# A change to a kernel

A Trainium2 kernel in Tile. Each change is traced through the code before it is run; then its result is given, and at the end why.

## The inputs

From the reference program:

~~~python
D_MODEL = 1024
BATCH = 1
SEQ = 256
DEPTH = 2
CHUNK = 64
Q_BLOCK = 128
SSD_HEADS = 16
SSD_HEAD_DIM = 64
SSD_INNER = SSD_HEADS * SSD_HEAD_DIM
SSD_GROUPS = 2
SSD_STATE = 128
SSD_CONV = 4
SSD_CONV_DIM = SSD_INNER + 2 * SSD_GROUPS * SSD_STATE
SB_HEADS = 8
SB_HEAD_DIM = 64
SB_WIDTH = SB_HEADS * SB_HEAD_DIM
MLA_HEADS = 8
MLA_Q_RANK = 256
MLA_KV_RANK = 128
MLA_NOPE = 64
MLA_ROPE = 32
MLA_V = 64
ROPE_THETA = 10000.0
FOX_HEADS = 8
FOX_HEAD_DIM = 64
FOX_WIDTH = FOX_HEADS * FOX_HEAD_DIM
EVEN_IN = SSD_INNER + SSD_CONV_DIM + SSD_HEADS + 3 * SB_WIDTH
EVEN_OUT = SSD_INNER + SB_WIDTH
ODD_IN = MLA_Q_RANK + MLA_KV_RANK + MLA_ROPE + 3 * FOX_WIDTH + FOX_HEADS
ODD_OUT = MLA_HEADS * MLA_V + FOX_WIDTH
MOE_GROUPS = 4
MOE_EXPERTS_PER_GROUP = 4
MOE_EXPERTS = MOE_GROUPS * MOE_EXPERTS_PER_GROUP
MOE_TOP_K = 2
MOE_FF = 256
DEEPNORM_ALPHA = (2.0 * DEPTH) ** 0.25
DEEPNORM_BETA = (8.0 * DEPTH) ** -0.25
LN_EPS = 1e-5
RMS_EPS = 1e-6
N_EVEN = (DEPTH + 1) // 2
def setup_inputs(seed=0):
    out = dict(first_inputs(seed))
    for name, value in second_inputs(seed + 1).items():
        if name != "x":
            out[name + "_2"] = value
    return out
def setup_inputs(seed=0):
    import zlib
    import numpy as np
    out = dict(_drawn_inputs(seed))
    spreads = {}
    factors = {'ev_d_skip': 6.202,
     'ev_norm_g': 2.96,
     'od_q_norm_g': 8.0,
     'od_kv_norm_g': 8.0,
     'moe_b_group': 8.0,
     'moe_b_expert': 4.306,
     'l1_da_q_norm_2': 3.183,
     'l1_da_k_norm_2': 3.714,
     'l1_da_lambda_q1_2': 2.964,
     'l1_da_lambda_q2_2': 3.185,
     'l1_da_subln_2': 3.279,
     'l1_moe_norm_2': 3.969}
    for name, (base, spread) in spreads.items():
        noise = np.random.default_rng([zlib.crc32(name.encode()), seed]).standard_normal(out[name].shape)
        drawn = base * np.exp(spread * noise) if base else spread * noise
        out[name] = __import__('jax').numpy.asarray(drawn.astype(out[name].dtype))
    for name, factor in factors.items():
        out[name] = (out[name] * factor).astype(out[name].dtype)
    return out
~~~

## The kernel

This version passes the check below. Parts that the changes do not touch are left out, as marked.

~~~python
import math
from contextlib import ExitStack, contextmanager, nullcontext
import numpy as np
import concourse.bass as bass
import concourse.tile as tile
from concourse import mybir
from concourse.bass import ds
from concourse._compat import with_exitstack
F32 = mybir.dt.float32
F32R = mybir.dt.float32r
BF = mybir.dt.bfloat16
I32 = mybir.dt.int32
AF = mybir.ActivationFunctionType
OP = mybir.AluOpType
AX = mybir.AxisListType
P = 128
D = 1024
S = 256
ALPHA = 4.0 ** 0.25
NEG = -1e30
CAP1 = 64
CAP2 = 128
SMALL = 5
SEQ = (0, 5, 1, 2, 6, 3, 4, 7)
LAMBDA_INIT = 0.8 - 0.6 * math.exp(-0.3)
WBUFS = dict(raw=5, wx=7)
PBUFS = dict(acc=3, tp=2, ms=2, av=1)
SPLIT = 2
AHEAD = 100
FA, FB = 0, 4
W1, WG, W2 = 20, 0, 16
FC, FD = 4, 7
DTC = 3
W0, FH = 8, 2
WP, WQ = 0, 2
H1, H2 = 0, 1
MID = 0
HB = 2
W3 = 8
XL = 1
PRE = "t4/t2/t1/t0"
ORDER = "ACDF"
BUFS = {
    "even": dict(t8=3, t4=7, t2=6, t1=2, t0=2, tz=16),
    "odd": dict(t8=4, t4=5, t2=5, t1=2, t0=6, tz=16),
    "moe1": dict(t8=3, t4=3, t2=5, t1=3, t0=4, tz=16, hz=4, beside=1),
    "sg": dict(t8=6, t4=2, t2=4, t1=1, t0=3, tz=8),
    "ffn": dict(t8=7, t4=0, t2=4, t1=1, t0=1, tz=16),
    "diff": dict(t8=0, t4=7, t2=8, t1=4, t0=8, tz=24, hd=8, acc=3, av=1),
    "moe2": dict(t8=1, t4=0, t2=5, t1=3, t0=4, tz=16, hh=7, hl=7, more=2, beside=1),
}
def two_pi_pieces():
    rest, pieces = 2.0 * math.pi, []
    for _ in range(3):
        e = math.floor(math.log2(rest))
        q = 2.0 ** (e - 7)
        piece = math.floor(rest / q) * q
        pieces.append(piece)
        rest -= piece
    pieces.append(float(np.float32(rest)))
    return pieces
class Fused:
    def __init__(self, ctx, tc, A):
        self.tc, self.nc, self.A = tc, tc.nc, A
        self.cp = ctx.enter_context(tc.tile_pool(name="consts", bufs=1))
        self.xp = ctx.enter_context(tc.tile_pool(name="xs", bufs=2))
        self.pp = ctx.enter_context(tc.tile_pool(name="psum", bufs=1, space=bass.MemoryType.PSUM))
        self.wp = ctx.enter_context(tc.tile_pool(name="weights", bufs=1))
        self.hp = ctx.enter_context(tc.tile_pool(name="inputs", bufs=1))
# ... lines 70 to 76 left out
    def phase(self, name):
        self.bufs = {**WBUFS, **PBUFS, **BUFS[name]}
        with self.tc.tile_pool(name=self.name(name), bufs=1, reuse_waits="tile") as self.ap:
            for tag in PRE.split("/") if PRE and name == "moe1" else ():
                self.T([P, {"t0": 128, "t1": 256, "t2": 512, "t4": 1024, "tz": 32}[tag]], tag=tag)
            yield
    def X(self):
        return self.xp.tile([P, 2, D], F32, name=self.name("x"), tag="x")
    def name(self, s="t"):
        self.n += 1
        return f"{s}_{self.n}"
    def T(self, shape, dtype=F32, tag=None, name=None):
        size = int(np.prod(shape[1:])) * (2 if dtype == BF else 4)
        if tag is None:
            tag = next(t for t, b in (("tz", 128), ("t0", 512), ("t1", 1024), ("t2", 2048), ("t4", 4096), ("t8", 8192)) if size <= b)
        return self.ap.tile(shape, dtype, name=self.name(tag), tag=tag, bufs=self.bufs[tag])
    def HL(self, shape, dtype=F32R):
        return self.hp.tile(shape, dtype, name=self.name("hl"), tag="hl", bufs=2)
    def PS(self, shape, tag, dtype=F32):
        return self.pp.tile(shape, dtype, name=self.name(tag), tag=tag, bufs=PBUFS[tag])
    def C(self, shape, dtype=F32):
        n = self.name("c")
        return self.cp.tile(shape, dtype, name=n, tag=n)
    def selector(self, h):
        return self.picks[:, h:h + 1].to_broadcast([96, P])
    def rows(self, src, n, width):
        nc = self.nc
        out, rest = self.T([96, width], BF), self.T([n, width])
        nc.vector.memset(out, 0.0)
        nc.vector.tensor_copy(out[0:n], src)
        self.tt(rest, src, out[0:n], OP.subtract)
        nc.vector.tensor_copy(out[32:32 + n], rest)
        self.tt(rest, rest, out[32:32 + n], OP.subtract)
        nc.vector.tensor_copy(out[64:64 + n], rest)
        return out
    def act(self, out, in_, func=AF.Copy, **kw):
        return self.nc.scalar.activation(out, in_, func, **kw)
    def tt(self, out, a, b, op):
        return self.nc.vector.tensor_tensor(out, a, b, op=op)
    def ts(self, out, a, s1, s2, op0, op1=None):
        if op1 is None:
            self.nc.vector.tensor_scalar(out, a, s1, s2, op0=op0)
        else:
            self.nc.vector.tensor_scalar(out, a, s1, s2, op0=op0, op1=op1)
    def stt(self, out, a, s, b, op0, op1, **kw):
        return self.nc.vector.scalar_tensor_tensor(out, a, s, b, op0=op0, op1=op1, **kw)
    def mm(self, out, lhsT, rhs, start, stop, **kw):
        return self.nc.tensor.matmul(out, lhsT, rhs, start=start, stop=stop, **kw)
    def mm3(self, out, h, l, wh, wl, start, stop):
        self.mm(out, h, wh, start, False)
        self.mm(out, h, wl, False, False)
        self.mm(out, l, wh, False, stop)
    def awake(self, ps, n):
        for _ in range(n):
            self.mm(ps, self.ident_bf, self.ident_bf[:, None, :].to_broadcast([P, 4, P]), True, True)
    def small_dma(self, out, in_):
        self.nc.gpsimd.dma_start(out, in_)
    def constants(self):
        nc, A = self.nc, self.A
        tmp = ExitStack()
        tp = tmp.enter_context(self.tc.tile_pool(name="setup", bufs=1))
        jp = tp.tile([P, P], I32, name="jp")
# ... lines 139 to 169 left out
        slots = tp.tile([P, P], F32, name="slots")
        ji = tp.tile([P, P], I32, name="ji")
# ... lines 172 to 175 left out
        self.before = {}
        for n in (4, 8):
            ij = tp.tile([P, n, n], I32, name=f"ij{n}")
# ... lines 179 to 186 left out
        nc, A = self.nc, self.A
        def row(ap, n):
            t = self.C([P, n])
            nc.sync.dma_start(t, ap.partition_broadcast(P))
            return t
# ... lines 192 to 202 left out
        rows, at = self.T([64, P]), 0
# ... lines 204 to 211 left out
        def turn():
            ps = self.PS([P, 64], "tp")
            self.nc.tensor.transpose(ps, rows, self.ident[0:64, 0:64])
            self.nc.vector.tensor_copy(cols, ps)
        return turn
    def gcol(self, n, k):
        i, c = self.col[n]
        return self.cols[i][:, c + k:c + k + 1]
    def halved(self, m, n):
        wx = self.wp.tile([P, 2, m, n], F32R, name=self.name("wx"), tag="wx", bufs=WBUFS["wx"])
        return wx[:, 0], wx[:, 1]
    def whole(self, *shape):
        more = self.bufs.get("more", 0)
        n, self.wholes = sum(WBUFS.values()) + more, self.wholes + 1
        if self.wholes % n < WBUFS["raw"]:
            tag = "raw"
        else:
            tag = "more" if self.wholes % n < WBUFS["raw"] + more else "wx"
        return self.piece("whole", [P, *shape], tag)
    def piece(self, name, shape, tag):
        if tag == "more":
            return self.ap.tile(shape, F32, name=self.name(name), tag=tag, bufs=self.bufs[tag])
        return self.wp.tile(shape, F32, name=self.name(name), tag=tag, bufs=WBUFS[tag])
    def slab(self, src, k, n):
        nc = self.nc
        self.raws += 1
        at = self.raws % (WBUFS["raw"] + self.bufs.get("more", 0))
        raw = self.piece("raw", [P, k, n], "raw" if at < WBUFS["raw"] else "more")
        nc.sync.dma_start(raw, src)
        m = k // SPLIT if k % SPLIT == 0 else k
        hs, ls = [], []
        for a in range(0, k, m):
            h, l = self.halved(m, n)
            hold = self.holds.pop(0) if self.holds else None
            with self.tc.issue_after(hold.ins) if hold else nullcontext():
                nc.scalar.copy(h, raw[:, a:a + m])
            fence = self.fences.pop(0) if self.fences else None
            with self.tc.issue_after(fence.ins) if fence else nullcontext():
                self.tt(l, raw[:, a:a + m], h.bitcast(F32), OP.subtract)
            hs += [h[:, i] for i in range(m)]
            ls += [l[:, i] for i in range(m)]
        return hs, ls
    def lone(self, src, k, n):
        raw = self.T([P, k, n], tag="t4")
        self.nc.sync.dma_start(raw, src)
        h, l = (self.T([P, k, n], F32R, tag="t4") for _ in range(2))
        self.split(h, l, raw)
        return [h[:, i] for i in range(k)], [l[:, i] for i in range(k)]
    def kslab(self, w, k0, nk, c0, n):
        return self.slab(w[k0 * P:(k0 + nk) * P, c0:c0 + n].rearrange("(k p) c -> p k c", p=P), nk, n)
    def split(self, h, l, src, scale=None):
        if scale is None:
            self.upper_part = self.nc.scalar.copy(h, src)
            return self.tt(l, src, h.bitcast(F32), OP.subtract)
        else:
            self.upper_part = self.act(h, src, AF.Copy, scale=scale)
            return self.stt(l, src, scale, h.bitcast(F32), OP.mult, OP.subtract)
    def transpose_split(self, x, nkb, gain=None, tag=None, early=False):
        if early:
            h, l = (self.HL([P, nkb, S]) for _ in range(2))
        else:
            h, l = (self.T([P, nkb, S], F32R, tag=tag) for _ in range(2))
        for t in range(2):
            with self.tc.high_priority(AHEAD) if t == 0 and early else nullcontext():
                self.transpose_tokens(x, t, h, l, nkb, gain)
        return h, l
    def transpose_tokens(self, x, t, h, l, nkb, gain):
        s = slice(t * P, (t + 1) * P)
        for k in range(0, nkb, 4):
            n = min(4, nkb - k)
            ps = self.PS([P, 4, P], "tp")
            for a in range(n):
                self.moved = self.nc.tensor.transpose(ps[:, a], x[:, t, (k + a) * P:(k + a + 1) * P], self.ident)
            if gain is None:
                self.turned = self.split(h[:, k:k + n, s], l[:, k:k + n, s], ps[:, 0:n])
            else:
                for a in range(n):
                    self.turned = self.split(h[:, k + a, s], l[:, k + a, s], ps[:, a], self.gcol(gain, 0 if gain == "subln" else k + a))
    def blocks(self, h, l):
        return [(h[:, k], l[:, k]) for k in range(h.shape[1])]
    def gemm_x(self, xs, w, c0, n, evac, tag="acc", late=0):
        pieces = [(hl[a:a + 4], k0 + a) for hl, k0 in xs for a in range(0, len(hl), 4)]
        ps = [self.PS([P, n], tag) for _ in range(2)]
        def part(t, i, wh, wl):
            hl = pieces[i][0]
            s = slice(t * P, (t + 1) * P)
            for k, (h, l) in enumerate(hl):
                self.mm3(ps[t], h[:, s], l[:, s], wh[k], wl[k], i == 0 and k == 0, i == len(pieces) - 1 and k == len(hl) - 1)
        held = []
        for i, (hl, k0) in enumerate(pieces):
            held.append((i, *self.kslab(w, k0, len(hl), c0, n)))
            if i < len(pieces) - late:
                for t in range(2):
                    part(t, *held[-1])
                held.pop()
        for t in range(2):
            for piece in held:
                part(t, *piece)
            evac(t, ps[t])
    def gemm_w(self, h, l, nkb, w, c0, n, evac, tag="acc"):
        wh, wl = self.kslab(w, 0, nkb, c0, n)
        ps = self.PS([P, n // P, S], tag)
        for b in range(n // P):
            for k in range(nkb):
                s = slice(b * P, (b + 1) * P)
                self.mm(ps[:, b], wh[k][:, s], h[:, k], k == 0, False)
                self.mm(ps[:, b], wl[k][:, s], h[:, k], False, False)
                self.mm(ps[:, b], wh[k][:, s], l[:, k], False, k == nkb - 1)
        evac(ps)
    def rstd(self, var, eps, scale, n=2):
        v = self.T([P, n])
        self.ts(v, var, scale, eps, OP.mult, OP.add)
        r = self.T([P, n])
        self.nc.gpsimd.tensor_tensor(r, v, self.rsq[:, 0:n], op=OP.pow)
        return r
    def rstd_log(self, var, eps, scale, shape):
        v, r, u, o = (self.T(shape) for _ in range(4))
        self.ts(v, var, scale, eps, OP.mult, OP.add)
        self.act(r, v, AF.Ln)
        self.act(r, r, AF.Exp, scale=-0.5)
        self.stt(u, r, -0.5, v, OP.mult, OP.mult)
        self.tt(u, u, r, OP.mult)
        self.stt(o, u, 1.5, r, OP.add, OP.mult)
        return o
    def rms_scale(self, x, width, eps, scratch=None):
        ss = self.T([P, 2])
        for t in range(2):
            junk = self.T([P, width]) if scratch is None else scratch[:, t]
            self.act(junk, x[:, t], AF.Square, accum_out=ss[:, t:t + 1])
        return self.rstd(ss, eps, 1.0 / width)
    def norm_rows(self, n, layer):
        rows = self.T([P, 2, D])
        for i, a in enumerate("gb"):
            self.small_dma(rows[:, i], self.A[f"{n}_{a}"][layer].partition_broadcast(P))
        return rows
    def layer_norm(self, r, rows):
        nc = self.nc
        grow, brow = rows[:, 0], rows[:, 1]
        for t in range(2):
            st, mv = self.T([P, 2, 6]), self.T([P, 2])
            for c in range(2):
                nc.vector.bn_stats(st[:, c], r[:, t, c * 512:(c + 1) * 512])
            nc.vector.bn_aggr(mv, st)
            rs = self.rstd(mv[:, 1:2], 1e-5, 1.0, 1)
            half = [slice(c * 512, (c + 1) * 512) for c in range(2)]
            for c in half:
                self.stt(r[:, t, c], r[:, t, c], mv[:, 0:1], grow[:, c], OP.subtract, OP.mult)
            for c in half:
                last = self.stt(r[:, t, c], r[:, t, c], rs, brow[:, c], OP.mult, OP.add)
        self.fences = [None] * 2 + [last] * 4
        return r
    def exp_and_log(self):
        self.tc.keep_in_program_order(self.nc.scalar.preload_act_table_set("natural_log_exp_and_others"))
    def softplus(self, x, n, out):
        a, e, w, l = (self.T([P, n]) for _ in range(4))
        self.ts(a, x, -1.0, None, OP.mult)
        self.tt(a, a, x, OP.max)
        self.act(e, a, AF.Exp, scale=-1.0)
        self.act(l, e, AF.Ln, bias=1.0)
        self.ts(w, e, 1.0, None, OP.add)
        d, q = self.T([P, n]), self.T([P, n])
        self.ts(d, w, 1.0, None, OP.subtract)
        self.ts(q, d, 1e-30, None, OP.max)
        self.nc.vector.reciprocal(q, q)
        self.tt(q, q, e, OP.mult)
        self.tt(l, l, q, OP.mult)
        self.stt(d, d, 0.0, e, OP.is_equal, OP.mult)
        self.tt(l, l, d, OP.add)
        self.stt(out, x, 0.0, l, OP.max, OP.add)
    def even_mixer(self, x):
        nc, A = self.nc, self.A
        w = A["ev_w_in"][0]
        turn = self.columns(nc.scalar, (("conv_w", A["ev_conv_w"][0].rearrange("j c -> (j c)")), ("conv_b", A["ev_conv_b"][0])))
        h, l = self.transpose_split(x, 8, early=True)
        self.fences, self.holds = [self.turned] * FH, [self.upper_part] * FH
        with self.tc.issue_after(self.moved.ins):
            self.awake(self.PS([P, 512], "av"), W0)
        xsT = self.T([P, 8, S])
        bcT = self.T([P, 4, S])
        out = [xsT[:, b] if b < 8 else bcT[:, b - 8] for b in range(12)]
        def convolve(c):
            def conv(ps):
                if c == 0:
                    turn()
                for a in range(2):
                    b, t = 2 * c + a, out[2 * c + a]
                    self.upper_part = self.act(t, ps[:, a], AF.Identity, scale=self.gcol("conv_w", 36 + b), bias=self.gcol("conv_b", b))
                    for j in range(3):
                        o = 3 - j
                        self.turned = self.stt(t[:, o:], ps[:, a, 0:S - o], self.gcol("conv_w", 12 * j + b), t[:, o:], OP.mult, OP.add)
            self.gemm_w(h, l, 8, w, 1024 + 256 * c, 256, conv)
        for c in range(DTC):
# ... lines 404 to 407 left out
        raw = self.T([P, 2, 16])
# ... lines 409 to 555 left out
    def out_proj(self, xs, w, x, r, alpha):
        for c in range(2):
            s = slice(512 * c, 512 * c + 512)
            self.gemm_x(xs, w, 512 * c, 512,
                        lambda t, ps: self.stt(r[:, t, s], x[:, t, s], alpha, ps, OP.mult, OP.add), late=2 * c)
    def ranks(self, rank, lg, sets, n):
        nc = self.nc
        shape = [P, sets, n, n]
        gt, ge = self.T(shape), self.T(shape)
        other, own = lg[:, :, None, :].to_broadcast(shape), lg[:, :, :, None].to_broadcast(shape)
        self.tt(gt, other, own, OP.is_gt)
        self.tt(ge, other, own, OP.is_ge)
        flat = [P, sets, n * n]
        mask = self.before[n].rearrange("p i j -> p (i j)")[:, None, :].to_broadcast(flat)
        nc.vector.copy_predicated(gt.rearrange("p s i j -> p s (i j)"), mask, ge.rearrange("p s i j -> p s (i j)"))
        nc.vector.tensor_reduce(rank, gt, AX.X, OP.add)
    def narrow(self, *ws, queue=None):
        n, at = sum(w.shape[1] for w in ws), 0
        raw, wc = self.C([P, 8, n]), self.C([P, 8, 2 * n], F32R)
        for w in ws:
            (queue or self.nc.gpsimd).dma_start(raw[:, :, at:at + w.shape[1]], w.rearrange("(k p) c -> p k c", p=P))
            at += w.shape[1]
        return raw, wc
    def small_proj(self, h, l, wc, out, bias=None):
        raw, wc = wc
# ... lines 581 to 596 left out
    def columns_of(self, *ws):
        n, at = sum(w.shape[1] for w in ws), 0
        wc = self.C([P, 8, n])
        for w in ws:
            self.nc.sync.dma_start(wc[:, :, at:at + w.shape[1]], w.rearrange("(k p) c -> p k c", p=P))
            at += w.shape[1]
        return wc
    def logits(self, x, w, choose, bias=None, parts=True):
        th, tl = (self.T([P, 2, D], F32R) if parts else None for _ in range(2))
        n = w.shape[2]
        out, xT = self.T([P, 2, n]), self.HL([P, 8, S], F32)
        def half(t, c):
            if parts:
                self.split(th[:, t, c:c + 512], tl[:, t, c:c + 512], x[:, t, c:c + 512])
# ... lines 611 to 630 left out
    def places(self, chosen, ne, counts=False):
        ps = self.PS([P, 2 + counts, ne], "ms")
        self.mm(ps[:, 0], self.ordered_bf, chosen[:, 0], True, True)
        self.mm(ps[:, 1], self.ones_bf, chosen[:, 0], True, False)
        self.placed = self.mm(ps[:, 1], self.ordered_bf, chosen[:, 1], False, True)
        if counts:
            self.mm(ps[:, 2], self.ones_bf, chosen[:, 0], True, False)
            self.placed = self.mm(ps[:, 2], self.ones_bf, chosen[:, 1], False, True)
        return ps
    def beyond(self, pos, gate, cap, ne):
        nc = self.nc
        over = self.T([P, 2, ne])
        limit = 1000.0 + cap - 0.5 if cap else 0.0
        self.stt(over, pos, limit, gate, OP.is_ge, OP.mult)
        far = self.T([P, 1])
        nc.vector.tensor_reduce(far, pos, AX.XY, OP.max)
        pf = self.PS([1, P], "ms")
        nc.tensor.transpose(pf, far, self.ident)
        cnt = self.T([1, 1])
        nc.vector.tensor_reduce(cnt, pf, AX.X, OP.max)
        ci = self.T([1, 1], I32)
        self.ts(ci, cnt, 0.5 - limit, 0.0, OP.add, OP.max)
        return over, ci
    def moe1(self, x, layer):
        nc, A = self.nc, self.A
        r = self.X()
        E = 16
        rank, gsel, chosen = self.T([P, 2, 5, 4]), self.T([P, 2, 4]), self.T([P, 2, 4, 4], BF)
        def choose(t, lg):
            self.ranks(rank[:, t], lg.rearrange("p (s i) -> p s i", i=4), 5, 4)
            self.ts(gsel[:, t], rank[:, t, 0], 0.5, None, OP.is_lt)
            self.stt(chosen[:, t], rank[:, t, 1:5], 1.5, gsel[:, t, :, None].to_broadcast([P, 4, 4]), OP.is_lt, OP.mult)
# ... lines 663 to 668 left out
        def one_hot(q, pos):
            return self.tt(oh[:, :, q:q + 4], self.slots_k[:, None, None, 0:CAP1].to_broadcast([P, 2, 4, CAP1]),
                           pos[:, :, q:q + 4, None].to_broadcast([P, 2, 4, CAP1]), OP.is_equal)
        one_hot(0, found)
        nc.vector.tensor_copy(pos, found)
        psr = [self.PS([P, 512], a) for a in ("acc", "acc", "acc", "av")]
# ... lines 675 to 679 left out
        order = ExitStack()
        order.enter_context(self.tc.manual_schedule(engines={mybir.EngineType.PE}))
        xgs = {}
        def gather(q, k):
            if k == 0:
                xgs[q] = self.HL([P, 8, 4, CAP1], F32)
            ps = self.PS([P, 4, CAP1], "ms" if q == 0 and k % 2 else "tp")
            for i, p in enumerate((th, tl)):
                for t in range(2):
                    self.mm(ps, p[:, t, k * P:(k + 1) * P], oh[:, t, 4 * q:4 * q + 4], i == 0 and t == 0, i == 1 and t == 1)
            if k % 2:
                nc.vector.tensor_copy(xgs[q][:, k], ps)
            else:
                nc.scalar.copy(xgs[q][:, k], ps)
        ohp = oh.rearrange("p t (q j) c -> p t q (j c)", j=2)
        beside = self.T([P, 2, P + 2 * E], F32R, tag="beside")
        def turn(p):
            ps = self.PS([P, 2, P + 2 * E], "tp")
            for t in range(2):
                self.mm(ps[:, t], ohp[:, t, p], beside[:, t], True, True)
            gcol = self.T([P, 1])
            for j in range(2):
                r = slice(64 * j, 64 * j + 64)
                nc.vector.tensor_reduce(gcol[r], ps[r, :, P + 2 * p + j::E], AX.XY, OP.add)
            oht = self.T([P, 2, P], F32R)
            nc.scalar.copy(oht, ps[:, :, 0:P])
            return gcol, oht.rearrange("p t c -> p (t c)")
        def up(p, a, ps):
            ws = []
            for j in range(2):
                w = self.whole(4, 2, 256)
                for i, n in enumerate(("moe_w_gate", "moe_w_up")):
                    nc.sync.dma_start(w[:, :, i], A[n][layer, 2 * p + j, 512 * a:512 * a + 512].rearrange("(k p) c -> p k c", p=P))
                ws.append(w)
            for k in range(4):
                for j in range(2):
                    self.mm(ps[64 * j:64 * j + 64], xgs[p // 2][:, 4 * a + k, 2 * (p % 2) + j], ws[j][:, k],
                            a == 0 and k == 0, a == 1 and k == 3)
        def product(ps):
            hid = self.T([P, 256])
            self.act(hid, ps[:, 0], AF.Silu)
            self.tt(hid, hid, ps[:, 1], OP.mult)
            return hid
        def fold(hid):
            ps, hs = self.PS([P, 2, P], "tp"), self.T([P, 2, P])
            for f in range(2):
                nc.tensor.transpose(ps[:, f], hid[:, f * P:(f + 1) * P], self.ident)
            nc.scalar.copy(hs, ps)
            return hs
        def down(p, hs, gcol):
            ws, parts = [], []
            for j in range(2):
                ws.append(self.whole(2, D))
                nc.sync.dma_start(ws[j], A["moe_w_down"][layer, 2 * p + j].rearrange("(k p) c -> p k c", p=P))
            for c in range(2):
                ps = self.PS([P, 512], "tp")
                for f in range(2):
                    for j in range(2):
                        r = slice(64 * j, 64 * j + 64)
                        self.mm(ps[r], hs[:, f, r], ws[j][:, f, 512 * c:512 * c + 512], f == 0, f == 1)
                yh, yl = self.T([P, 512], F32R), self.T([P, 512], F32R)
                self.split(yh, yl, ps, gcol)
                parts.append((yh, yl))
            return parts
        def scatter(p, oht, parts):
            for t in range(2):
                o = oht[:, t * P:(t + 1) * P]
                for c, (yh, yl) in enumerate(parts):
                    self.mm(psr[2 * t + c], o, yh, p == 0, False)
                    self.mm(psr[2 * t + c], o, yl, False, p == E // 2 - 1)
        for k in range(8):
            gather(0, k)
        one_hot(4, pos)
        mx, ex = self.T([P, 10, 1]), self.T([P, 10, 4])
        nc.vector.tensor_reduce(mx, sets, AX.X, OP.max)
        self.tt(ex, sets, mx.to_broadcast([P, 10, 4]), OP.subtract)
        self.act(ex, ex, AF.Exp)
        ev = ex.rearrange("p (t s) i -> p t s i", t=2)
        two = self.T([P, 2, 4, 4])
        for t in range(2):
            self.stt(two[:, t], rank[:, t, 1:5], 1.5, ev[:, t, 1:5], OP.is_lt, OP.mult)
        den, gs = self.T([P, 2, 4]), self.T([P, 2, 1])
        nc.vector.tensor_reduce(den, two, AX.X, OP.add)
# ... lines 763 to 768 left out
        gate = gate.rearrange("p t g i -> p t (g i)")
        nc.scalar.copy(beside[:, :, 0:P], self.ident[:, None, :].to_broadcast([P, 2, P]))
        self.split(beside[:, :, P:P + E], beside[:, :, P + E:], gate)
        one_hot(8, pos)
        one_hot(12, pos)
        hid, later = None, None
        for p in range(E // 2 + 1):
            more = p < E // 2
            ahead = iter([(p // 2 + 1, 4 * (p % 2) + k) for k in range(4)] if p < 6 else [])
            def some(at):
                for _ in range(ORDER.count(at) if at else 4):
                    for i in ahead:
                        gather(*i)
                        break
# ... lines 783 to 786 left out
            if p:
                hs = fold(hid)
            if later:
                scatter(*later)
                later = None
                some("B")
            if more:
                back = turn(p)
                some("C")
                up(p, 1, psu)
                some("D")
                hid = product(psu)
            if p:
                later = (p - 1, given[1], down(p - 1, hs, given[0]))
            some("")
            given = back
            if p == 1:
                over, cnt = self.beyond(pos, gate, CAP1, E)
            if p == 6:
                rows = self.norm_rows("ln2", layer)
        scatter(*later)
        order.close()
        for t in range(2):
            for c in range(2):
                s = slice(512 * c, 512 * c + 512)
                self.stt(r[:, t, s], x[:, t, s], ALPHA, psr[2 * t + c], OP.mult, OP.add)
        with self.overflow(self.lone, cnt, lambda: self.transpose_split(x, 8, early=True), over, r, E, 256, A["moe_w_gate"][layer], A["moe_w_up"][layer], A["moe_w_down"][layer]):
            pass
        return self.layer_norm(r, rows)
    @contextmanager
    def overflow(self, load, cnt, inputs, over, r, ne, ff, wg, wu, wd):
        nc, tc = self.nc, self.tc
        n = nc.values_load(cnt, min_val=0, max_val=S)
        with tc.If(n > 0):
            hT, lT = inputs()
            with tc.For_i(0, ne) as e:
                g = self.T([P, 2])
                for t in range(2):
                    nc.vector.tensor_copy(g[:, t:t + 1], over[:, t, ds(e, 1)])
                with tc.For_i(0, ff // P) as c:
                    pair = []
                    for w in (wg, wu):
                        src = w[ds(e, 1), :, ds(c * P, P)].rearrange("o (k p) c -> p (o k) c", p=P)
                        h, l = load(src, 8, P)
                        ps = self.PS([P, S], "ms")
                        for k in range(8):
                            self.mm(ps, h[k], hT[:, k], k == 0, False)
                            self.mm(ps, l[k], hT[:, k], False, False)
                            self.mm(ps, h[k], lT[:, k], False, k == 7)
                        pair.append(ps)
                    hid = self.T([P, S])
                    self.act(hid, pair[0], AF.Silu)
                    self.tt(hid, hid, pair[1], OP.mult)
                    hh, hl = self.T([P, S], F32R), self.T([P, S], F32R)
                    self.split(hh, hl, hid)
                    h, l = load(wd[ds(e, 1), ds(c * P, P), :].rearrange("o p d -> p o d"), 1, D)
                    for t in range(2):
                        for a in range(2):
                            s = slice(512 * a, 512 * a + 512)
                            ps = self.PS([P, 512], "tp")
                            self.mm3(ps, hh[:, t * P:(t + 1) * P], hl[:, t * P:(t + 1) * P], h[0][:, s], l[0][:, s], True, True)
                            self.stt(r[:, t, s], ps, g[:, t:t + 1], r[:, t, s], OP.mult, OP.add)
            yield
    def masked(self, ps, n, mask, stop=False):
        return self.mm(ps[:, :, n - P:n], self.ident_bf, mask[:, None, :].to_broadcast([P, 2, P]), True, stop, skip_group_check=True)
    def more(self, ps, lhsT, rhs, stop=False):
        return self.mm(ps, lhsT, rhs, False, stop, skip_group_check=True)
    def softmax(self, ps, nh, ns, scale):
        nc = self.nc
        mx = self.T([P, nh])
        nc.vector.tensor_reduce(mx, ps, AX.X, OP.max)
        self.ts(mx, mx, -scale, None, OP.mult)
        e, s = self.T([P, nh, ns]), self.T([P, nh])
        for i in range(nh):
            self.act(e[:, i], ps[:, i], AF.Exp, scale=scale, bias=mx[:, i:i + 1], accum_out=s[:, i:i + 1])
        nc.vector.reciprocal(s, s)
        return e, s
    def probs_T(self, p0, p1):
        ps = self.PS([P, 384], "tp")
        self.nc.tensor.transpose(ps[:, 0:128], p0, self.ident)
        self.nc.tensor.transpose(ps[:, 128:256], p1[:, 0:128], self.ident)
        self.nc.tensor.transpose(ps[:, 256:384], p1[:, 128:256], self.ident)
        pT = self.T([P, 384])
        self.nc.scalar.copy(pT, ps)
        return pT
    def rope(self, x1, x2, cos, sin, shape):
        a, b, c, d = (self.T(shape) for _ in range(4))
        self.tt(a, x1, cos, OP.mult)
        self.tt(b, x2, sin, OP.mult)
        self.tt(c, x2, cos, OP.mult)
        self.tt(d, x1, sin, OP.mult)
        self.tt(x1, a, b, OP.subtract)
        self.tt(x2, c, d, OP.add)
    def odd_mixer(self, x):
        nc, A = self.nc, self.A
        w = A["od_w_in"][0]
        h, l = self.transpose_split(x, 8, early=True)
        cs = self.T([P, 2, 2, 16])
        self.small_dma(cs, A["mla_rope"].rearrange("(t p) i c -> p t i c", p=P))
# ... lines 886 to 917 left out
            def kv(t, ps, c=c):
                p = ps.rearrange("p (h d) -> p h d", d=P)
                nc.scalar.copy(km[:, t, 4 * c:4 * c + 4, 0:64], p[:, :, 0:64])
                nc.vector.tensor_copy(vm[:, t, 4 * c:4 * c + 4], p[:, :, 64:128])
# ... lines 922 to 935 left out
        def mla_score(sets):
            for ps, t, n, pair in sets:
                self.masked(ps, n, self.chunk_bf)
            for ps, t, n, pair in sets:
                for j, hd in enumerate(pair):
                    self.more(ps[:, j], qT[0:96, hd, t * P:(t + 1) * P], kT[0:96, hd, 0:n], j == 1)
        def fox_score(sets):
            for ps, t, n, pair in sets:
                self.masked(ps, n, self.causal_bf)
                for j, hd in enumerate(pair):
                    last = self.more(ps[:, j], self.selector(hd), nfh[:, 0:n])
            with self.tc.issue_after(last.ins):
                for j in range(2):
                    for ps, t, n, pair in sets:
                        hd = pair[j]
                        r = slice(64 * (hd % 2), 64 * (hd % 2) + 64)
                        self.more(ps[:, j], fq[r, hd // 2, t * P:(t + 1) * P], fk[r, hd // 2, 0:n], j == 1)
        def attend(sets, score, scale, v, o):
            pT = {}
            steps = [(t, n, pair) for t, n in ((0, P), (1, S)) for pair in sets]
# ... lines 956 to 985 left out
    def token_scale(self, x):
        nc = self.nc
        ms = self.T([P, 2])
        for t in range(2):
            st, mv = (self.hp.tile(z, F32, name=self.name("st"), tag=f"st{len(z)}", bufs=2) for z in ([P, 2, 6], [P, 2]))
            for c in range(2):
                nc.vector.bn_stats(st[:, c], x[:, t, c * 512:(c + 1) * 512])
            nc.vector.bn_aggr(mv, st)
            self.stt(ms[:, t:t + 1], mv[:, 0:1], mv[:, 0:1], mv[:, 1:2], OP.mult, OP.add)
        return self.rstd(ms, 1e-6, 1.0)
    def token_row(self, col):
        ps = self.PS([P, S], "ms")
        for t in range(2):
            self.mm(ps[:, t * P:(t + 1) * P], col[:, t:t + 1].to_broadcast([P, P]), self.ident, True, True)
        row = self.T([P, S])
        self.nc.scalar.copy(row, ps)
        return row[:, None, :].to_broadcast([P, 2, S])
    def normed(self, x):
        y, rs = self.T([P, 2, D]), self.token_scale(x)
        for t in range(2):
            self.ts(y[:, t], x[:, t], rs[:, t:t + 1], None, OP.mult)
        return y
    def spatial_mixer(self, x):
        nc, A = self.nc, self.A
# ... lines 1010 to 1030 left out
            def ev(t, ps, c=c):
                s = slice(512 * c, 512 * c + 512)
                self.act(v[t][:, s], ps, AF.Gelu_apprx_tanh, scale=rx[:, t:t + 1])
                junk = self.T([P, 512])
                self.act(junk, v[t][:, s], AF.Square, accum_out=ss[:, t, c:c + 1])
# ... lines 1036 to 1062 left out
    def dense_ffn(self, x):
        A = self.A
# ... lines 1065 to 1084 left out
        nc, A = self.nc, self.A
# ... lines 1086 to 1110 left out
        self.act(cos, ang, AF.Sin, scale=0.5)
# ... lines 1112 to 1122 left out
    def diff_attention(self, x):
        nc, A = self.nc, self.A
# ... lines 1125 to 1134 left out
            def ev(t, ps):
                p = ps.rearrange("p (h d) -> p h d", d=64)
                self.tt(o[:, t], p, gains[i][:, None, :].to_broadcast([P, 8, 64]), OP.mult)
                sq = self.T([P, 8, 64])
                self.act(sq, p, AF.Square)
                nc.vector.tensor_reduce(ss[:, t], sq, AX.X, OP.add)
# ... lines 1141 to 1147 left out
        def turned(o):
            oT = self.T([P, 4, S])
            f = o.rearrange("p t h d -> p t (h d)")
            for b in range(0, 4, 2):
                ps = self.PS([P, 2, S], "tp")
                for j in range(2):
                    for t in range(2):
                        nc.tensor.transpose(ps[:, j, t * P:(t + 1) * P], f[:, t, (b + j) * P:(b + j + 1) * P], self.ident)
                nc.scalar.copy(oT[:, b:b + 2], ps)
            return oT
        def inputs(c):
            q, rq = project(0, c)
            k, rk = project(1, c)
            self.tt(k, k, rk[:, :, :, None].to_broadcast([P, 2, 8, 64]), OP.mult)
            return turned(q), rq, turned(k)
        def values(c):
            v = self.T([P, 2, 512])
            self.gemm_x([(self.blocks(h, l), 0)], w, 2048 + 512 * c, 512,
                        lambda t, ps: self.act(v[:, t], ps, AF.Copy, scale=rx[:, t:t + 1]))
            return v
        def weights(qT, rq, kT, hp):
            es = []
            for t, n in ((0, P), (1, S)):
                pair = [self.PS([P, 2, n], "ms") for _ in range(2)]
                for ps in pair:
                    last = self.masked(ps, n, self.causal_bf)
                with self.tc.issue_after(last.ins):
                    for j in range(2):
                        for c, ps in enumerate(pair):
                            r = slice(64 * c, 64 * c + 64)
                            self.more(ps[:, j], qT[r, hp + j, t * P:(t + 1) * P], kT[r, hp + j, 0:n], j == 1)
                for c, ps in enumerate(pair):
                    rows = rq[:, t].rearrange("p (h c) -> p h c", c=2)[:, hp:hp + 2, c]
                    mx = self.T([P, 2])
                    nc.vector.tensor_reduce(mx, ps, AX.X, OP.max)
                    self.stt(mx, mx, -1.0, rows, OP.mult, OP.mult)
                    e, s = self.T([P, 2, n]), self.T([P, 2])
                    for j in range(2):
                        self.act(e[:, j], ps[:, j], AF.Exp, scale=rows[:, j:j + 1], bias=mx[:, j:j + 1], accum_out=s[:, j:j + 1])
                    es.append((e, s))
            probs, inv = [], self.T([P, 2, 2])
            for t in range(2):
                (e0, s0), (e1, s1) = es[2 * t:2 * t + 2]
                nc.vector.reciprocal(s1, s1)
                ratio = self.T([P, 2])
                self.stt(ratio, s1, neg_lam, s0, OP.mult, OP.mult)
                nc.vector.reciprocal(inv[:, t], s0)
                for j in range(2):
                    self.stt(e0[:, j], e1[:, j], ratio[:, j:j + 1], e0[:, j], OP.mult, OP.add)
                probs.append(e0)
            return probs, inv
        def attend(probs, v, hp):
            pso = self.PS([P, 2, 2, P], ("av", "ms")[hp // 2])
            for j in range(2):
                pT = self.probs_T(*(e[:, j] for e in probs))
                vh = slice((hp + j) * P, (hp + j) * P + P)
                self.mm(pso[:, 0, j], pT[:, 0:128], v[:, 0, vh], True, True)
                self.mm(pso[:, 1, j], pT[:, 128:256], v[:, 0, vh], True, False)
                self.mm(pso[:, 1, j], pT[:, 256:384], v[:, 1, vh], False, True)
            return pso
        def finish(pso, inv):
            o, sq, ss, inv2 = self.T([P, 2, 2, P]), self.T([P, 2, 2, P]), self.T([P, 2, 2]), self.T([P, 2, 2])
            self.tt(inv2, inv, inv, OP.mult)
            self.act(sq, pso, AF.Square)
            nc.vector.tensor_reduce(ss, sq, AX.X, OP.add)
            self.tt(ss, ss, inv2, OP.mult)
            rs = self.rstd_log(ss, 1e-6, 1.0 / P, [P, 2, 2])
            self.tt(inv2, inv, rs, OP.mult)
            self.tt(o, pso, inv2[:, :, :, None].to_broadcast([P, 2, 2, P]), OP.mult)
            return self.blocks(*self.transpose_split(o.rearrange("p t h d -> p t (h d)"), 2, "subln", "hd"))
        heads = []
        for c in range(2):
            given = inputs(c)
            both = [weights(*given, hp) for hp in (0, 2)]
            v = values(c)
            outs = [attend(probs, v, hp) for hp, (probs, _) in zip((0, 2), both)]
            for pso, (_, inv) in zip(outs, both):
                heads += finish(pso, inv)
        r = self.X()
        self.out_proj([(heads, 0)], A["l1_da_w_out_2"], x, r, 1.0)
        return r
    def moe2(self, x, out):
        nc, A = self.nc, self.A
        E, FF = 8, 3584
        names = "l1_moe_w_gate_2", "l1_moe_w_up_2", "l1_moe_w_down_2"
        self.wholes = self.raws = -1
        lg, rank, chosen = self.T([P, 2, 8]), self.T([P, 2, 8]), self.T([P, 2, 8], BF)
        def choose(t, lg):
            self.ranks(rank[:, t:t + 1], lg[:, None], 1, 8)
            self.ts(chosen[:, t], rank[:, t], 1.5, None, OP.is_lt)
        raw, _, _ = self.logits(x, self.rt2_w, choose, parts=False)
        rx = self.token_scale(x)
        found, slot = self.places(chosen, E, True), self.T([P, 2, E])
        oh = self.T([P, 2, E, CAP2], F32R)
        def one_hot(p, n, at):
            if p < SMALL:
                return self.tt(oh[:, :, p:p + n], self.slots_k[:, None, None, :].to_broadcast([P, 2, n, CAP2]),
                               at.to_broadcast([P, 2, n, CAP2]), OP.is_equal)
            for i in range(n):
                o = oh[:, :, p + i].rearrange("p t (j c) -> p t j c", c=CAP1)
                self.tt(o, self.slots_k[:, None, None, 0:CAP1].to_broadcast([P, 2, 2, CAP1]),
                        at[:, :, i:i + 1].to_broadcast([P, 2, 2, CAP1]), OP.is_equal)
# ... lines 1250 to 1254 left out
        ohf = oh.bitcast(F32)
        psr = [self.PS([P, 512], a) for a in ("acc", "acc", "acc", "av")]
        order = ExitStack()
        order.enter_context(self.tc.manual_schedule(engines={mybir.EngineType.PE}))
        inputs, known = {}, {}
        self.awake(psr[3], W2)
        with self.tc.issue_after(self.placed.ins):
            self.awake(psr[3], WQ)
        def gather(p, k):
            if k == 0:
                xp = self.HL([P, 2, 8, CAP2])
                inputs[p] = xp[:, 0], xp[:, 1]
            xH, xL = inputs[p]
            ps = self.PS([P, CAP2], "ms" if p == 0 and k % 2 else "tp")
            for t in range(2):
                self.mm(ps, x[:, t, k * P:(k + 1) * P], ohf[:, t, p], t == 0, t == 1)
            last = self.split(xH[:, k], xL[:, k], ps, self.gcol("l1_moe", k))
            if p == 0:
                self.awake(psr[3], WG)
            return last
        def gather_small(p, k):
            if k == 0:
                inputs[p] = self.xp.tile([P, 8, E - p, CAP1], F32, name=self.name("xg"), tag="x")
            ps = self.PS([P, E - p, CAP1], "tp")
            for t in range(2):
                self.mm(ps, x[:, t, k * P:(k + 1) * P], ohf[:, t, p:E, 0:CAP1], t == 0, t == 1)
            self.act(inputs[p][:, k], ps, AF.Copy, scale=self.gcol("l1_moe", k))
        def source(p, i, k0, nk, c0, n):
            w = A[names[i]][0:1] if p == 0 else A[names[i]][ds(known[p], 1)]
            return w[:, k0 * P:(k0 + nk) * P, c0:c0 + n].rearrange("o (k p) c -> p (o k) c", p=P)
        def up(p, c, i):
            xH, xL = inputs[p]
            ps = self.PS([P, 512], "ms")
            for a in range(2):
                wh, wl = self.slab(source(p, i, 4 * a, 4, 512 * c, 512), 4, 512)
                if a == MID:
                    while middle:
                        middle.pop(0)()
                for k in range(4):
                    self.mm3(ps, xH[:, 4 * a + k], xL[:, 4 * a + k], wh[k], wl[k],
                             a == 0 and k == 0, a == 1 and k == 3)
            return ps
        def up_small(p, c):
# ... lines 1298 to 1309 left out
            return ps
        def turn(hid, hids):
            ps = self.PS([P, 4, P], "tp")
            for i in range(4):
                nc.tensor.transpose(ps[:, i], hid[:, i * P:(i + 1) * P], self.ident)
            hh, hl = self.T([P, 4, P], F32R, tag="hh"), self.T([P, 4, P], F32R, tag="hl")
            self.split(hh, hl, ps)
            hids.append((hh, hl))
        def turn_small(hid, hids):
            ps = self.PS([P, 4, CAP1], "tp")
            for i in range(4):
                nc.tensor.transpose(ps[:, i], hid[64:128, i * P:(i + 1) * P], self.ident[64:128, 64:128])
            hids.append(self.T([P, 4, CAP1], tag="hh"))
            nc.scalar.copy(hids[-1], ps)
        def scatter(first, last, c, oht, yh, yl):
            for t in range(2):
                s = oht[:, t * P:(t + 1) * P]
                self.mm(psr[2 * t + c], s, yh, first, False)
                self.mm(psr[2 * t + c], s, yl, False, last)
        def scatter_small(first, last, oht, yh, yl):
            for t in range(2):
                for y in (yh, yl):
                    for c in range(2):
                        r = slice(64 * c, 64 * c + 64)
                        self.mm(psr[2 * t + c], oht[r, t * P:(t + 1) * P], y[r], first and y is yh, last and y is yl)
        beside = self.T([P, 2, P + 2 * E + 2], F32R, tag="beside")
        def columns(p, scol=None):
            ps = self.PS([P, 2, P + 2 * E + 2], "tp")
            for t in range(2):
                self.mm(ps[:, t], oh[:, t, p], beside[:, t], True, True)
            gcol, oht = self.T([P, 1]), self.T([P, 2, P], F32R)
            if scol is not None:
                nc.vector.tensor_reduce(scol, ps[:, :, P + 2 * E:], AX.XY, OP.add)
            nc.vector.tensor_reduce(gcol, ps[:, :, P + p:P + 2 * E:E], AX.XY, OP.add)
            nc.scalar.copy(oht, ps[:, :, 0:P])
            return gcol, oht.rearrange("p t c -> p (t c)")
        later, middle = [], []
        def catch_up():
            while later:
                f, args = later.pop(0)
                f(*args)
# ... lines 1351 to 1353 left out
        for at, p in enumerate(SEQ):
# ... lines 1355 to 1358 left out
            def some():
                for f, args in ahead:
                    f(*args)
                    break
# ... lines 1363 to 1396 left out
                    def by_place(v):
                        o, m = self.T([P, 2, E]), self.T([P, 2, E, E])
                        self.tt(m, v[:, :, None, :].to_broadcast([P, 2, E, E]), to[:, None].to_broadcast([P, 2, E, E]), OP.mult)
                        nc.vector.tensor_reduce(o, m, AX.X, OP.add)
                        return o
# ... lines 1402 to 1471 left out
def host_constants():
    freq = np.float32(10000.0) ** (-(np.arange(0, 32, 2, dtype=np.float32) / np.float32(32)))
    ang = np.arange(S, dtype=np.float32)[:, None] * freq.astype(np.float32)[None, :]
    rope = np.stack([np.cos(ang), np.sin(ang)], 1).astype(np.float32)
    f2 = np.float32(1.0) / (np.float32(500000.0) ** (np.arange(0, 16, 2, dtype=np.float32) / np.float32(16)))
    return {"mla_rope": rope, "rope_freq": f2.astype(np.float32)}
_HOST = host_constants()
# ... lines 1479 to 1482 left out
    for layer, mixer in enumerate((k.even_mixer, k.odd_mixer)):
# ... lines 1484 to 1492 left out
_INS = [
# ... lines 1494 to 1505 left out
_OUTS = [((1, S, D), 'float32')]
def kernel(**inputs):
# ... lines 1508 to 1511 left out
    arrays, A = {}, {}
    given = {n: np.ascontiguousarray(inputs[n]) for n in _INS}
    given.update(_HOST)
    for name, a in given.items():
        arrays[f"in_{name}_dram"] = a
        A[name] = nc.dram_tensor(f"in_{name}_dram", a.shape, mybir.dt.from_np(a.dtype), kind="ExternalInput").ap()
    outs = []
    for i, (shape, dtype) in enumerate(_OUTS):
        outs.append(nc.dram_tensor(f"out_{i}_dram", shape, mybir.dt.from_np(np.dtype(dtype)), kind="ExternalOutput").ap())
# ... lines 1521 to 1525 left out
~~~

## The check

Each version is built for the chip and then run in the instruction-level simulator with its race detector on. The run must end, and the outputs must be finite and agree with the reference within bounds. A version can fail by a data race, a semaphore race, a deadlock, NaN or inf, wrong values, a read of memory that it has not written, or a refusal by the build. The simulator fills memory that was never written with NaN and refuses most reads of bytes that still belong to an earlier tile. Tile gives a tile its slot at its first write; tiles of one tag take their slots in the order in which the code first writes them, while other ready work may be reordered; a deadlock over slots is found when the kernel is built.

## Change 1, to the kernel above

~~~diff
--- before.py
+++ after.py
@@ -43,7 +43,7 @@
 BUFS = {
     "even": dict(t8=3, t4=7, t2=6, t1=2, t0=2, tz=16),
     "odd": dict(t8=4, t4=5, t2=5, t1=2, t0=6, tz=16),
-    "moe1": dict(t8=3, t4=3, t2=5, t1=3, t0=4, tz=16, hz=4, beside=1),
+    "moe1": dict(t8=3, t4=3, t2=5, t1=3, t0=4, tz=16, hz=4, beside=1, ov=3),
     "sg": dict(t8=6, t4=2, t2=4, t1=1, t0=3, tz=8),
     "ffn": dict(t8=7, t4=0, t2=4, t1=1, t0=1, tz=16),
     "diff": dict(t8=0, t4=7, t2=8, t1=4, t0=8, tz=24, hd=8, acc=3, av=1),
@@ -356,7 +356,6 @@
             half = [slice(c * 512, (c + 1) * 512) for c in range(2)]
             for c in half:
                 self.stt(r[:, t, c], r[:, t, c], mv[:, 0:1], grow[:, c], OP.subtract, OP.mult)
-            for c in half:
                 last = self.stt(r[:, t, c], r[:, t, c], rs, brow[:, c], OP.mult, OP.add)
         self.fences = [None] * 2 + [last] * 4
         return r
@@ -742,9 +741,9 @@
                 parts.append((yh, yl))
             return parts
         def scatter(p, oht, parts):
-            for t in range(2):
-                o = oht[:, t * P:(t + 1) * P]
-                for c, (yh, yl) in enumerate(parts):
+            for c, (yh, yl) in enumerate(parts):
+                for t in range(2):
+                    o = oht[:, t * P:(t + 1) * P]
                     self.mm(psr[2 * t + c], o, yh, p == 0, False)
                     self.mm(psr[2 * t + c], o, yl, False, p == E // 2 - 1)
         for k in range(8):
@@ -802,16 +801,21 @@
             given = back
             if p == 1:
                 over, cnt = self.beyond(pos, gate, CAP1, E)
+            if p == 3:
+                for t in range(2):
+                    self.act(r[:, t], x[:, t], AF.Copy, scale=ALPHA)
             if p == 6:
                 rows = self.norm_rows("ln2", layer)
+                order.close()
+                with self.overflow(self.lone, cnt, lambda: self.transpose_split(x, 8, tag="t8"), over, r, E, 256, A["moe_w_gate"][layer], A["moe_w_up"][layer], A["moe_w_down"][layer]):
+                    pass
+                order.enter_context(self.tc.manual_schedule(engines={mybir.EngineType.PE}))
         scatter(*later)
         order.close()
         for t in range(2):
             for c in range(2):
                 s = slice(512 * c, 512 * c + 512)
-                self.stt(r[:, t, s], x[:, t, s], ALPHA, psr[2 * t + c], OP.mult, OP.add)
-        with self.overflow(self.lone, cnt, lambda: self.transpose_split(x, 8, early=True), over, r, E, 256, A["moe_w_gate"][layer], A["moe_w_up"][layer], A["moe_w_down"][layer]):
-            pass
+                self.tt(r[:, t, s], r[:, t, s], psr[2 * t + c], OP.add)
         return self.layer_norm(r, rows)
     @contextmanager
     def overflow(self, load, cnt, inputs, over, r, ne, ff, wg, wu, wd):
@@ -834,10 +838,11 @@
                             self.mm(ps, l[k], hT[:, k], False, False)
                             self.mm(ps, h[k], lT[:, k], False, k == 7)
                         pair.append(ps)
-                    hid = self.T([P, S])
+                    tag = "ov" if "ov" in self.bufs else None
+                    hid = self.T([P, S], tag=tag)
                     self.act(hid, pair[0], AF.Silu)
                     self.tt(hid, hid, pair[1], OP.mult)
-                    hh, hl = self.T([P, S], F32R), self.T([P, S], F32R)
+                    hh, hl = self.T([P, S], F32R, tag=tag), self.T([P, S], F32R, tag=tag)
                     self.split(hh, hl, hid)
                     h, l = load(wd[ds(e, 1), ds(c * P, P), :].rearrange("o p d -> p o d"), 1, D)
                     for t in range(2):
~~~

### Trace

**Step 1. The diff, hunk by hunk.**
- `BUFS["moe1"]`: adds a tag `ov` with 3 slots.
- `layer_norm`: the two `for c in half` loops become one, over columns 0:512 and 512:1024 of `r[:, t]`.
- `scatter`: the order of `t` and `c` is exchanged; it touches the four banks in `psr`.
- Loop at `p == 3`: ScalarE writes `r[:, t]` as ALPHA·x.
- Loop at `p == 6`: closes `order`, runs `overflow` with `transpose_split(x, 8, tag="t8")`, then enters a new manual schedule for PE.
- Tail: `tt` adds `psr[2 * t + c]` to `r`; the old overflow call is gone.
- `overflow`: `hid`, `hh`, `hl` take tag `ov` where it exists.

**Step 2. `layer_norm`.** For c = 0, the first `stt` makes (r − mean)·grow on 0:512, and the second multiplies by `rs` and adds `brow` on the same columns. c = 1 uses other columns. `mv` and `rs` are written by code before the loop, since `bn_aggr` and `self.rstd(...)` stand above it. The second `stt` reads what the one just before it wrote on VectorE. The Trainium skill's VectorE page says the DRAIN alone does not make such a read safe; a semaphore is needed, and Tile generates it from the tile's dependency. `last` still names the final instruction. Values do not change.

**Step 3. `scatter`.** `psr` is `("acc", "acc", "acc", "av")`, four banks. Old order of banks: 0, 1, 2, 3; new order: 0, 2, 1, 3. In each bank `yh` still comes before `yl`, start is true for `yh` at p = 0 only, and stop is true for `yl` at p = 7 only. Each bank has its own group, so no start clears another's bits. This hunk is harmless.

**Step 4. `r` at `p == 3`.** `r = self.X()` takes one of 2 slots of tag `x`; the other holds `x`. The first write formerly came after the last scatter; now `self.act(r[:, t], x[:, t], AF.Copy, scale=ALPHA)` is first, and t = 0, 1 fill all 2×1024 columns. Overflow then adds into written bytes, and the tail adds `psr` with one PSUM input per VectorE instruction. The sum is ALPHA·x + overflow + psr: the old terms in a different order, with different rounding. Could a value be counted twice? No: the old `stt` with ALPHA was removed.

**Step 5. Overflow between accumulations in PSUM.** After p = 6, scatters 0 to 4 have been issued (`later` set in trip p holds p − 1 and is scattered in trip p + 1), so 5, 6 and 7 remain. Overflow takes `ms` for `pair` and `tp` for transposes and outputs. The banks add up to acc 3 + tp 2 + ms 2 + av 1 = 8, and `psr` owns acc and av. No overflow matmul's start falls in a `psr` bank. The line that makes `psu` is left out; its only printed reader at p = 6, `hid = product(psu)`, stands before the new call.

**Step 6. The small tags at p = 6.** Live across the call in the 1024-byte tag `t1`: `hid` of p = 6 ([P,256]), the `oht` in `later` (p = 5), and the `oht` in `given` (p = 6). That is 3 of `t1=3`, so `hid`, `hh`, `hl` of overflow could not fit there; `ov=3` covers them exactly. In `t2`, two pairs `yh`, `yl` are held, 4 of 5, and overflow's lone loads name `t4`: raw, h, l of 4096 bytes, 3 of 3, recycled per load. These close. Growth is 3 KiB per partition; the pool total cannot be formed from the printed lines.

**Step 7. Tag `t8`, 3 slots.** Each 8192-byte request counts.
- `th`, `tl` in `logits`: [P,2,1024] F32R, 8192 bytes. Last read by `gather`; `ahead` is nonempty for `p < 6` only, so both can be released before the call.
- `oh`: 16 experts of `CAP1` = 64 over 2 token tiles, as `one_hot` and `ohp` show: 2·16·64·4 = 8192 bytes. Its creation is left out. With the default rule of `T`, 8192 gives `t8`; `moe2`'s printed `oh` uses that rule, with `t8=1` there. The `hl` tag with 2 slots cannot hold it: `xT` and rotating `xgs` need both.
- `rows` from `norm_rows`: [P,2,D] F32, 8192 bytes, `t8`.
- New: `hT`, `lT`, [P,8,256] F32R, 8·256·4 = 8192 bytes each, `tag="t8"`.

**Step 8. When each is released.** `rows` is created at p = 6 before overflow and read in `layer_norm(r, rows)` after everything. `oh` is read by `self.mm(ps[:, t], ohp[:, t, p], beside[:, t], True, True)` in `turn(p)`; `more` holds to p = 7, so the last read comes in the trip after the call.

Slots at p = 6: {th, tl, oh}. `rows` takes the slot of `th` or `tl` once the q = 3 gathers finish. `hT` takes the other. `lT` needs a third, and only `oh` or `rows` occupies it.

**Step 9. Could that slot come free?** `hT` and `lT` are both read by every up matmul of the loops: `h[k], hT[:, k]` and `h[k], lT[:, k]`. So `hT` cannot give its slot to `lT`. `oh` waits for `turn(7)`. Could `turn(7)` be moved ahead of the If? The If is one unit that the instructions of `turn(7)` cannot enter. `turn(7)` needs a `tp` bank after overflow's in first-write order. `rows` waits for `layer_norm`, which needs overflow's `r`. Thus `lT` waits for work that waits for the block holding `lT`. Formerly `early=True` put both in `hl`, and the call came after the last turn, so `oh` was already free.

**Step 10. The remaining place.** `order.close()` then `enter_context` reuses an emptied ExitStack, and the later `order.close()` ends the second schedule; Python allows this. `over` and `cnt` come from p = 1, before the call.

**Step 11. Weighing.** Values, PSUM groups and the other tags hold. The demand on `t8` is four live tiles (`oh`, `rows`, `hT`, `lT`) for three slots, on every schedule and whether or not the branch is taken, since slots are assigned at build. The one reservation is the unseen line creating `oh`. The forecast is a slot deadlock found when the kernel is built.

Verdict before the run: it deadlocks (chance of passing: 14 in 100).

### Result

The version deadlocked.

~~~text
DeadlockException: Deadlock detected!
Tile t8_448_2668 (needed by I-2667, BassTileConditionalBlock from kernel.py::824) is waiting for a slot of tag 't8' of pool 'moe1_246' (bufs=3); only 2 of that tag's slots are held (by t8_271_1898, t8_447_2649), but this control-flow block can't start until as many are free as its body uses.
Tile wx_522_3012 (needed by I-3013, InstTensorCopy from kernel.py::247) is waiting for a slot of tag 'wx' of pool 'weights' (bufs=7); all of that tag's slots are held by whole_475_2826, whole_481_2858, whole_482_2861, whole_484_2875, whole_485_2877, whole_494_2910, whole_495_2912.
Tile raw_579_3321 (needed by I-3322, InstDMACopy from kernel.py::240) is waiting for a slot of tag 'raw' of pool 'weights' (bufs=5); all of that tag's slots are held by raw_521_3010, raw_524_3042, raw_566_3200, raw_570_3258, whole_474_2823.
If the tiles on a line above must be live at the same time, raise bufs= for their tag or give some of them another tag.
  line 1526, in kernel: with _tile.TileContext(nc) as tc:
~~~

## Trying a fix

Steps 7 to 9 found this fault: `t8_448_2668` is likely `hT`, and the held `t8_271_1898` and `t8_447_2649` are likely `oh` and `rows`. Only `rows` can wait: creating it after the block leaves two slots without enlarging the pool.

~~~diff
--- before.py
+++ after.py
@@ -806,8 +806,8 @@
                     self.act(r[:, t], x[:, t], AF.Copy, scale=ALPHA)
             if p == 6:
-                rows = self.norm_rows("ln2", layer)
                 order.close()
                 with self.overflow(self.lone, cnt, lambda: self.transpose_split(x, 8, tag="t8"), over, r, E, 256, A["moe_w_gate"][layer], A["moe_w_up"][layer], A["moe_w_down"][layer]):
                     pass
+                rows = self.norm_rows("ln2", layer)
                 order.enter_context(self.tc.manual_schedule(engines={mybir.EngineType.PE}))
         scatter(*later)
~~~

One `t8` slot stays held before the block, so its body gets the two it needs; `rows` is first written after it and takes a slot that `hT` or `lT` gives back, before `layer_norm` reads it. The space total does not grow. A shortage in another tag of the body, such as `t4`, `tp` or `ms`, could have been hidden; the printed lines show none, so passing is likely. Chance of passing: 77 in 100.

The patched version passed the check.

The run confirms that one `t8` holder fewer before the block is enough, and that `t4`, `tp`, `ms` and the space for `ov` suffice for the check; nothing was run on a chip. The patch removes the shortage itself. It gives up loading `rows` ahead of or beside the block. That `t8_271_1898` was `oh` is inferred, since the line creating `oh` is left out.

## Why change 1 failed

The message gives the deciding rule: for the tiles first written in it, a control-flow block starts only when each tag has as many free slots as its body uses. The body uses two of `t8`, one was free, and the tiles in the way were still to be read after the block.

In the earlier kernel `early=True` put both halves in the two `hl` slots, and the call followed the last `turn`, so these lines asked nothing of `t8`.

On a chip. The build stops while the instructions are being ordered, so no program exists and nothing reaches a chip.

On a chip. The build stops while the instructions are being ordered, so no program exists and nothing reaches a chip.

The trace in hindsight. Steps 7 to 9 decided it.

Step 8 is false in "`hT` takes the other": `hT` never got a slot; the block claims both slots at once and stands before its first instruction. Step 9's circle stands, but the block as a whole waits, for both tiles at once, and not `lT` alone.

The 8192 bytes and the default tag of `oh` were inferred. The message shows a second long-lived `t8` tile beside `rows`, which supports that. Step 5's `psu` line is unseen, and the patched version keeps that order.

To carry over. When a Tile control-flow block is placed or moved, count for each tag the tiles first written before the block and still read after it, add the slots that its body uses for other tiles, and compare the sum with the tag's slots; the body's slots must be free, or already held by its own tiles, before it starts.
